# A change to a kernel

A Trainium2 kernel in raw Bass. Each change is traced through the code before it is run; then its result is given, and at the end why.

## The inputs

From the reference program:

~~~python
D_MODEL = 1024
BATCH = 1
SEQ = 256
DEPTH = 4
N_MIXERS = 3
D_FF = 2816
NORM_EPS = 1e-6
N_SUBLAYER_NORMS = 6
SWA_HEADS = 16
SWA_KV_HEADS = 4
SWA_GROUP = SWA_HEADS // SWA_KV_HEADS
SWA_HEAD_DIM = 64
SWA_WINDOW = 128
SWA_BLOCK = 128
GLA_HEADS = 4
GLA_DK = D_MODEL // 2
GLA_DV = D_MODEL
GLA_DK_HEAD = GLA_DK // GLA_HEADS
GLA_DV_HEAD = GLA_DV // GLA_HEADS
GLA_GATE_RANK = 16
GLA_GATE_TEMP = 16.0
GLA_CHUNK = 64
GLA_NORM_EPS = 1e-5
RWKV_HEAD_SIZE = 64
RWKV_HEADS = D_MODEL // RWKV_HEAD_SIZE
RWKV_DECAY_LORA = 64
RWKV_AAA_LORA = 64
RWKV_GATE_LORA = 160
RWKV_LNX_EPS = 64e-5
RWKV_N_SHIFT = 6
N_SWA_LAYERS = (DEPTH + 2) // 3
N_GLA_LAYERS = (DEPTH + 1) // 3
N_RWKV_LAYERS = DEPTH // 3
_first_inputs = first_inputs
_narrow_inputs = first_inputs
DEPTH_2 = 1
GRID_W = 64
DILATED_GROUPS = ((128, 1), (512, 4), (2048, 16))
N_GROUPS_A = len(DILATED_GROUPS)
HEADS_PER_GROUP_A = 8
HEAD_DIM_A = 64
N_HEADS_A = N_GROUPS_A * HEADS_PER_GROUP_A
BAND_BLK = 64
def setup_inputs(seed=0):
    out = dict(first_inputs(seed))
    for name, value in second_inputs(seed + 1).items():
        if name != "x":
            out[name + "_2"] = value
    return out
def setup_inputs(seed=0):
    import zlib
    import numpy as np
    out = dict(_drawn_inputs(seed))
    spreads = {}
    factors = {'ffn1_norm_2': 6.814,
     'mix_norm_2': 8.0,
     'b_gate_2': 42.023,
     'q_norm_2': 8.0,
     'k_norm_2': 8.0,
     'rel_bias_2': 4.531,
     'ffn2_norm_2': 7.075}
    for name, (base, spread) in spreads.items():
        noise = np.random.default_rng([zlib.crc32(name.encode()), seed]).standard_normal(out[name].shape)
        drawn = base * np.exp(spread * noise) if base else spread * noise
        out[name] = jnp.asarray(drawn.astype(out[name].dtype))
    for name, factor in factors.items():
        out[name] = (out[name] * factor).astype(out[name].dtype)
    return out
~~~

## The kernel

This version passes the check below. Parts that the changes do not touch are left out, as marked.

~~~python
import concourse.bass as bass
from concourse import mybir
from contextlib import ExitStack
F32 = mybir.dt.float32
U32 = mybir.dt.uint32
F32R = mybir.dt.float32r
ALU = mybir.AluOpType
ACT = mybir.ActivationFunctionType
AX = mybir.AxisListType.X
P = 128
SEQ = 256
NT = SEQ // P
D = 1024
KB = D // P
# ... lines 15 to 17 left out
RAW = 4
SPLIT = 2
IN_W = 2 * KB * P
SLOT = IN_W + D
ARRIVAL = 64
CH = 256
UNROLL = 4
WARM_NORM, WARM_BIAS, WARM_PLAIN, WARM_TOKENS = 13, 4, 3, 24
LOOPS = (FB - 2) // UNROLL - 1
MIX = 15518
class Stage:
# ... lines 29 to 35 stand in the diff
        self.evac, self.by, self.beside = evac, by, beside
        self.gate, self.up, self.down = gate, up, down
        self.post, self.pre, self.turn = post, pre, turn
        self.kb, self.src = kb, src
        self.items, self.max_blocks = items, max_blocks
# ... lines 41 to 47 stand in the diff
    def __init__(self, nc, mix, y, xh, xl, silu, hidden, ident, ones, sq_scratch, out_bank, gate_bank, turn_bank,
                 link, link_act, named, out_banks, emptied, high, low):
        self.out_banks, self.emptied, self.high, self.low = out_banks, emptied, high, low
        self.nc, self.mix, self.y, self.xh, self.xl = nc, mix, y, xh, xl
        self.silu, self.hidden, self.ident, self.ones, self.sq_scratch = silu, hidden, ident, ones, sq_scratch
        self.out_bank, self.gate_bank, self.turn_bank = out_bank, gate_bank, turn_bank
        self.link, self.link_act, self.named = link, link_act, named
class Chunk:
# ... lines 56 to 62 stand in the diff
def columns(w, lo, hi):
    v = w.rearrange("(k p) n -> p k n", p=P)
    return [Chunk(v.shape[1], min(CH, hi - c), [(0, v[:, :, c:min(c + CH, hi)])]) for c in range(lo, hi, CH)]
def half_rows(w):
    v = w.rearrange("(k p) n -> p k n", p=P)
# ... lines 68 to 71 left out
def along(ap, n):
    return ap.unsqueeze(2).to_broadcast([ap.shape[0], ap.shape[1], n])
def build(nc, io, out, stages):
    first = []
    u = 0
    for st in stages:
# ... lines 78 to 80 left out
    evac_at, at = {}, 0
    count = {}
    for s, st in enumerate(stages):
        st.at, st.u0 = s, first[s]
        st.e0 = at
        if st.kind == "proj" and st.dest == "gate":
            at += len([chunk for chunk in st.chunks if chunk.closes])
        st.nth = count.get(st.kind, 0)
        count[st.kind] = st.nth + 1
# ... lines 90 to 93 left out
    for st in crossings:
        st.turned0 = crossed
        crossed += st.turn
        st.post_gained = st.post is not None and st.post.norm
        gains[0] += st.post_gained
        gains[1] += st.pre is not None and not st.turn
        st.gains = tuple(gains)
        st.roots0 = tiles["post"] + tiles["pre"]
        tiles["post"] += NT * st.post_gained
        st.pre0 = tiles["pre"]
        tiles["pre"] += NT * (st.pre is not None)
    items = 0
    for st in stages:
# ... lines 107 to 110 left out
    for st in stages:
# ... lines 112 to 115 left out
    for st in stages:
# ... lines 117 to 120 left out
    with ctx:
# ... lines 122 to 125 left out
        raw = [sb(f"raw{i}", [P, SLOT]) for i in range(RAW)]
        high = [sb(f"high{i}", [P, SLOT], F32R) for i in range(SPLIT)]
        low = [sb(f"low{i}", [P, SLOT], F32R) for i in range(SPLIT)]
# ... lines 129 to 132 left out
        gain = [sb(f"gain{i}", [P, D]) for i in range(2)]
# ... lines 134 to 148 left out
        mix = sb("mix", [P, MIX])
        out_banks = ctx.enter_context(nc.psum_tensor("out_banks", [P, 4 * 512], F32))
# ... lines 151 to 154 left out
        arrived = [sem(f"weights_arrived{i}") for i in range(RAW)]
        high_ready = sem("high_ready")
        weights_split = sem("weights_split")
        weights_used = sem("weights_used")
        early_high = sem("early_high")
        early_low = sem("early_low")
        emptied = sem("emptied")
# ... lines 162 to 173 left out
        consts_loaded = sem("consts_loaded")
# ... lines 175 to 182 left out
        dve_link = sem("dve_link")
# ... lines 184 to 204 left out
        def passes(me, s):
# ... lines 206 to 210 left out
            if me == "pe" and then.kind == "proj" and then.x_wait is not None:
# ... lines 212 to 217 left out
        def tile_wait(eng, st, t):
# ... lines 219 to 223 left out
            else:
                eng.wait_ge(weights_used, last.u0 + last.units)
# ... lines 226 to 234 left out
        def split_early_pool(pool, st):
            u, w = st.u0 + 1, early_words(st)
            H, L = high[u % SPLIT][:, 0:w], low[u % SPLIT][:, 0:w]
            pool.wait_ge(arrived[u % RAW], ARRIVAL * (u // RAW + 1))
            pool.wait_ge(weights_used, st.u0)
            pool.wait_ge(y_ready, stages[st.at - 1].pre0 + NT)
            nc.gpsimd.tensor_copy(H, raw[u % RAW][:, 0:w]).then_inc(early_high, 1)
            pool.wait_ge(early_high, early_before(st) + 1)
            nc.gpsimd.tensor_tensor(L, raw[u % RAW][:, 0:w], H.bitcast(F32), ALU.subtract).then_inc(early_low, 1)
        def early_before(st):
            return len([x for x in stages[:st.at] if split_early(x)])
# ... lines 246 to 276 stand in the diff
            return min(words(st.u0 + 1), IN_W)
        def split_early_high(act, st):
            u, w = st.u0 + 1, early_words(st)
            act.wait_ge(arrived[u % RAW], ARRIVAL * (u // RAW + 1))
            if u >= 2 * SPLIT:
                act.wait_ge(weights_used, u - 2 * SPLIT + 1)
            nc.scalar.activation(high[u % SPLIT][:, 0:w], raw[u % RAW][:, 0:w], ACT.Copy).then_inc(early_high, 1)
        def split_early_low(dve, st):
            u, w = st.u0 + 1, early_words(st)
            dve.wait_ge(early_high, early_before(st) + 1)
            nc.vector.tensor_tensor(low[u % SPLIT][:, 0:w], raw[u % RAW][:, 0:w],
                                    high[u % SPLIT][:, 0:w].bitcast(F32), ALU.subtract).then_inc(early_low, 1)
        def load_unit(sp, u, parts, turn=0):
            if u >= RAW or not isinstance(turn, int):
                sp.wait_ge(weights_split, u - RAW + 1 + UNROLL * turn)
            for n, (dst, src) in enumerate(parts):
                last = n == len(parts) - 1
                sp.dma_start(dst, src).then_inc(arrived[u % RAW], ARRIVAL - 16 * (len(parts) - 1) if last else 16)
        def ffn_parts(st, q, at, down_at):
            slot = raw[(st.u0 + q) % RAW]
            parts = []
# ... lines 298 to 304 left out
        def x_wait(pe, st, k):
            before = stages[st.at - 1]
            if before.kind == "cross" and before.turn:
                pe.wait_ge(x_low, KB * before.turned0 + k + 1)
        def ffn_pe(pe, st):
            def unit(q, turn=0):
# ... lines 311 to 315 left out
                else:
                    pe.wait_ge(weights_split, u + 1 + UNROLL * turn)
                if q < FB:
                    if f + q >= 2:
                        pe.wait_ge(hidden_ready, f + q - 1 + UNROLL * turn)
                    for n in range(2):
                        for k in range(KB):
                            if q == 0 and n == 0:
                                x_wait(pe, st, k)
# ... lines 325 to 329 left out
                if q > 0:
                    pe.wait_ge(hidden_ready, f + q + UNROLL * turn)
                    if q == 1 and split_early(st):
                        pe.wait_ge(weights_split, u + 1)
# ... lines 334 to 344 left out
                    last.then_inc(weights_used, 1)
                else:
                    pe.drain().then_inc(weights_used, 1)
# ... lines 348 to 354 left out
        def ffn_act(act, st):
            def unit(q, turn=0):
                if q < FB:
# ... lines 358 to 364 left out
                    nc.scalar.activation(lows[:, :, :], halves[:, :, SEQ:2 * SEQ], ACT.Copy).then_inc(lows_copied, 1)
# ... lines 366 to 378 left out
        def ffn_dve(dve, st):
            def unit(q, turn=0):
                if q < FB:
# ... lines 382 to 389 left out
                    nc.vector.tensor_tensor(sums[:, :, :], lows[:, :, :], halves[:, :, 0:SEQ],
                                            ALU.add).then_inc(sums_ready, 1)
# ... lines 392 to 430 left out
        def proj_pe(pe, st):
            for c, chunk in enumerate(st.chunks):
                own_x = chunk.x or st.x
                ah, al = ([part[:, k, :] for k in range(KB)] for part in (xh, xl)) if own_x is None else own_x(env)
                u, kb, n = st.u0 + c, chunk.kb, chunk.n
# ... lines 436 to 512 left out
        def link(dve, ins):
            links[0] += 1
            ins.then_inc(dve_link, 1)
            dve.wait_ge(dve_link, links[0])
# ... lines 517 to 528 left out
        def squares_of(act, src, total, at=0):
            return nc.scalar.activation(sq_scratch[:, at:at + src.shape[-1]], src, ACT.Square, accum_out=total)
        def root_of(act, slot, scale, offset):
            nc.scalar.activation(root[:, slot:slot + 1], squares[:, slot:slot + 1], ACT.Sqrt, scale=scale * scale / D,
                                 bias=offset).then_inc(root_ready, 1)
        def cross_act(act, st):
# ... lines 535 to 559 left out
            if st.turn:
                act.wait_ge(columns_loaded[st.turned0 % 2], 16 * (st.turned0 // 2 + 1))
                for k in range(KB):
                    act.wait_ge(x_turned, KB // 2 * st.turned0 + k // 2 + 1)
                    nc.scalar.activation(xh[:, k, :], out_bank[k // 2][:, (k % 2) * SEQ:(k % 2 + 1) * SEQ], ACT.Copy,
                                         scale=gain_columns[st.turned0 % 2][:, k:k + 1]).then_inc(x_high, 1)
# ... lines 566 to 569 left out
        def cross_dve(dve, st):
# ... lines 571 to 575 left out
            def residual(t):
# ... lines 577 to 579 left out
                if st.post_gained:
                    dve.wait_ge(root_ready, roots + t + 1)
                    link(dve, v_.reciprocal(r, root[:, t:t + 1]))
                    ins = v_.scalar_tensor_tensor(h[:, t, :], y[:, t, :], r, h[:, t, :], ALU.mult, ALU.add)
                else:
                    tile_wait(dve, st, t)
                    ins = v_.scalar_tensor_tensor(h[:, t, :], out_banks[:, t * D:(t + 1) * D], post.scale, h[:, t, :], ALU.mult, ALU.add)
# ... lines 587 to 651 left out
        def cross_pe(pe, st):
            if tile_early(st):
                keep_warm(WARM_NORM + WARM_BIAS * (st.post_gained and st.post.bias is not None) if st.post_gained else WARM_PLAIN)
            for t in range(NT):
                pe.wait_ge(y_ready, st.pre0 + t + 1)
                for k in range(KB):
                    at = (k % 2) * SEQ + t * P
                    ins = nc.tensor.transpose(out_bank[k // 2][:, at:at + P], y[:, t, k * P:(k + 1) * P], ident[:, :])
                    if t == NT - 1 and k % 2 == 1:
                        ins.then_inc(x_turned, 1)
        def turn_act(act, st):
            for x, (t, g) in enumerate(turn_fills(st)):
                act.wait_ge(turned, st.fill0 + x + 1)
                nc.scalar.activation(xh[:, 4 * g:4 * g + 4, t * P:(t + 1) * P],
                                     turn_bank[x % 2][:, :].rearrange("p (k n) -> p k n", k=4), ACT.Copy).then_inc(turned_high, 1)
        def turn_dve(dve, st):
            for x, (t, g) in enumerate(turn_fills(st)):
                dve.wait_ge(turned_high, st.fill0 + x + 1)
                nc.vector.tensor_tensor(xl[:, 4 * g:4 * g + 4, t * P:(t + 1) * P],
                                        turn_bank[x % 2][:, :].rearrange("p (k n) -> p k n", k=4),
                                        xh[:, 4 * g:4 * g + 4, t * P:(t + 1) * P].bitcast(F32), ALU.subtract).then_inc(turned_low, 1)
# ... lines 673 to 707 left out
        def att_act(act, st):
            a0, n = st.first_item, st.items
            for step in range(n + 1):
                i = step
                if i < n:
# ... lines 713 to 721 left out
                    nc.scalar.activation(st.probs(i)[:, 0:it.keys], st.probs(i)[:, 0:it.keys], ACT.Exp,
                                         bias=st.negmax[:, i:i + 1], scale=st.scale,
# ... lines 724 to 735 left out
        def att_dve(dve, st):
            a0, n = st.first_item, st.items
            for step in range(n + 2):
                i = step
                if i < n:
# ... lines 741 to 756 left out
                    ins = nc.vector.tensor_reduce(nm, st.probs(i)[:, 0:it.keys], AX.X, ALU.max, negate=True)
                    if st.scale != 1.0:
                        link(dve, ins)
                        ins = nc.vector.tensor_scalar(nm, nm, st.scale, None, ALU.mult)
                    if st.sink is not None:
                        link(dve, ins)
                        ins = nc.vector.tensor_tensor(nm, nm, st.negsink(i), ALU.min)
                    ins.then_inc(att["max"], 1)
                i = step - 2
                if 0 <= i < n:
                    sm = st.sums[:, i:i + 1]
                    dve.wait_ge(att["values"], a0 + i + 1)
                    if st.sink is not None:
                        link(dve, nc.vector.tensor_tensor(sm, sm, st.sink_e[:, i:i + 1], ALU.add))
# ... lines 771 to 774 left out
        own_sems = {}
        def named(name):
            if name not in own_sems:
                own_sems[name] = sem(name)
# ... lines 779 to 785 stand in the diff
                st.setup(env, st)
            if st.kind == "cross" and st.post is not None and st.post.bias is not None:
                st.post.bias = st.post.bias(mix)
        final = y[:, :, :] if stages[-1].pre is not None else h[:, :, :]
        block = ctx.enter_context(nc.Block())
# ... lines 791 to 802 left out
        def _(pool):
            nc.gpsimd.memset(ones[:, :], 1.0).then_inc(ident_ready, 1)
            nc.gpsimd.memset(ln_eps[:, 0:1], EPS).then_inc(ident_ready, 1)
            nc.gpsimd.memset(ln_eps[:, 1:2], 4 * EPS).then_inc(ident_ready, 1)
            nc.gpsimd.memset(ident[:, :], 0.0).then_inc(ident_zero, 1)
            pool.wait_ge(ident_zero, 1)
            nc.gpsimd.affine_select(out=ident[:, :], in_=ident[:, :], compare_op=ALU.not_equal, fill=1.0,
                                    base=0, pattern=[[-1, P]], channel_multiplier=1).then_inc(ident_ready, 1)
# ... lines 811 to 816 stand in the diff
            act.wait_ge(ident_ready, 4)
            act.wait_ge(h_loaded, 16)
            n_loads = 0
            for s, st in enumerate(stages):
                if s and stages[s - 1].kind == "cross" and stages[s - 1] is not crossings[-1]:
                    load_gains(act, crossings[crossings.index(stages[s - 1]) + 1])
                for dst, src in st.loads if st.kind != "ffn" else []:
                    if dst == "halves":
                        dst = lambda mix: sq_scratch[:, 0:7 * P].rearrange("p (n s) -> p n s", n=7)
                    act.dma_start(dst(mix), src, allow_slow_non_contiguous=True).then_inc(consts_loaded, 16)
                {"load": lambda e, st: None, "ffn": ffn_act, "proj": proj_act, "cross": cross_act, "turn": turn_act, "attention": att_act,
                 "mixer": lambda e, st: st.act(env, e) if st.act else None}[st.kind](act, st)
                if st.loads:
                    n_loads += len(st.loads)
                    act.wait_ge(consts_loaded, 16 * n_loads)
# ... lines 832 to 855 left out
class Mix:
    def __init__(self, at=0):
        self.at = at
    def take(self, n, shape=None):
        lo = self.at
        self.at += n
        assert self.at <= MIX, self.at
        def place(mix, part=slice(0, P)):
# ... lines 864 to 870 left out
        self.scores, self.keys, self.bias, self.values, self.out = scores, keys, bias, values, out
SHARE = HEADS // KV
RING = 4
def swa(io, j, pre_gain, post_gain):
# ... lines 875 to 887 left out
    loads = [(bqk, io["c_swa_columns"][j]),
# ... lines 889 to 897 left out
    chunks = [k_chunks[0], q_chunks[0], v_chunks[0], q_chunks[1], k_chunks[1], q_chunks[2], q_chunks[3]]
    V_AT = 2
    Q_AT, K_AT = {1: 0, 3: 1, 5: 2, 6: 3}, {0: 0, 4: 1}
    READY = {0: 2, 1: 4, 2: 6, 3: 7}
    for c, bank in enumerate((1, 0, 1, 0, 0, 0, 0)):
        chunks[c].bank, chunks[c].feature_major = bank, c != V_AT
    def evac(e, c, bank, n):
        v_ = e.nc.vector
# ... lines 906 to 932 left out
    def beside_pe(e, pe, st, c, half):
# ... lines 934 to 1010 left out
    def beside_act(e, act, st, c):
        a0, s_ = stages[2].first_job, e.nc.scalar
# ... lines 1013 to 1068 left out
    def beside_dve(e, dve, st, c, emptied):
        a0, v_ = stages[2].first_job, e.nc.vector
# ... lines 1071 to 1144 left out
    stages = [Stage("pre", gain=pre_gain), Stage("turn", kb=KB),
              Stage("proj", chunks=chunks, dest="gate", evac=evac, by="dve", items=NT * KV, beside_pe=beside_pe,
                    beside_act=beside_act, beside_dve=beside_dve),
# ... lines 1148 to 1152 left out
    st = Stage("mixer", pe=pe, act=act, dve=dve)
    st.warm = warm
    return st
G_HEADS, G_DK, G_DV, G_RANK = 4, 128, 256, 16
# ... lines 1157 to 1159 left out
def gla(io, pre_gain, post_gain):
    w = io["gla_w_in"][0]
    QK, V = G_HEADS * G_DK, G_HEADS * G_DV
    m = Mix()
    qf, kf, b, z = (m.take(G_HEADS * SEQ, (G_HEADS, SEQ)) for _ in range(4))
    weights = z
# ... lines 1166 to 1168 left out
    scaled = [m.take(G_HEADS * SEQ, (G_HEADS, SEQ)) for _ in range(2)]
# ... lines 1170 to 1174 left out
    loads = [(masks, io["c_levels"]), (ng, spread(io["gla_norm_g"][0])),
             (bg, io["c_gla_columns"]),
             (lambda mix: w2(mix, rows), io["gla_w_gate2"][0])]
    Q_AT, K_AT, V_AT, GATE_AT, END = 1, 3, 5, 9, 13
    LEVELS = len(G_LEVELS)
    LAST_SET = LEVELS
    chunks = (columns(w, 2 * QK + 2 * V, 2 * QK + 2 * V + G_RANK) + columns(w, 0, 2 * QK)
              + columns(w, 2 * QK, 2 * QK + 2 * V))
    for c, chunk in enumerate(chunks):
        chunk.feature_major = c < V_AT
    def evac(e, c, bank, n):
# ... lines 1186 to 1188 left out
        if c < V_AT:
            dst, x, scale = (qf, c - Q_AT, G_DK ** -0.5) if c < K_AT else (kf, c - K_AT, 1.0)
# ... lines 1191 to 1197 left out
    def set_bank(e, s, part=None):
# ... lines 1199 to 1238 left out
    def beside_pe(e, pe, st, c, half):
# ... lines 1240 to 1256 left out
        if (c, half) in ((0, 0), (0, 1)):
            turn(e, pe, 2 + half)
    def high(e, hd):
# ... lines 1260 to 1270 left out
    def beside_act(e, act, st, c):
        s_ = e.nc.scalar
# ... lines 1273 to 1286 left out
        elif c == END - 1:
# ... lines 1288 to 1291 left out
            for hd in range(G_HEADS + 1):
                if hd < G_HEADS:
# ... lines 1294 to 1298 left out
                    s_.activation(rt(e.mix)[:, 2 * hd:2 * hd + 2], sq(e.mix)[:, 2 * hd:2 * hd + 2], ACT.Sqrt, scale=1.0 / G_DV,
                                  bias=eps(e.mix)).then_inc(e.named("gla_root"), 1)
# ... lines 1301 to 1303 left out
    def beside_dve(e, dve, st, c, emptied):
        v_ = e.nc.vector
# ... lines 1306 to 1311 left out
        def scale(l):
# ... lines 1313 to 1318 left out
        def add(s):
# ... lines 1320 to 1378 left out
    def low(e, dve, hd):
        dve.wait_ge(e.named("gla_high"), hd + 1)
        e.nc.vector.tensor_tensor(e.xl[:, 2 * hd:2 * hd + 2, :], e.turn_bank[hd % 2][:, :].rearrange("p (n s) -> p n s", n=2),
                         e.xh[:, 2 * hd:2 * hd + 2, :].bitcast(F32), ALU.subtract).then_inc(e.named("gla_low"), 1)
# ... lines 1383 to 1386 left out
    stages = [Stage("pre", gain=pre_gain), Stage("turn", kb=KB),
              Stage("proj", chunks=chunks, dest="gate", by="act", evac=evac, beside_pe=beside_pe, beside_act=beside_act,
                    beside_dve=beside_dve),
              Stage("proj", chunks=half_rows(io["gla_w_o"][0]), feature_major=False, dest="out", evac=None, x_wait=turned_wait,
                    flows=True, beside_pe=out_pe, beside_act=out_act, beside_dve=out_dve),
# ... lines 1392 to 1398 left out
R_HEADS, R_HD = 16, 64
R_PAIRS = R_HEADS // 2
# ... lines 1401 to 1414 left out
def rwkv(io, pre_gain, post_gain):
    SH = (R_PAIRS, SEQ)
# ... lines 1417 to 1419 left out
    dx, af = R1, R1
# ... lines 1421 to 1425 left out
    core = m.at
    lora, wa = m.take(D), m.take(SEQ)
    m = Mix(core)
    T1 = m.take(R_PAIRS * SEQ, SH)
    EP = m.take(2 * R_PAIRS * (P + 1), (2 * R_PAIRS, P + 1))
# ... lines 1431 to 1447 left out
    columns_of, one_ka = m.take(11 * KB), m.take(KB)
    mu = inner.take(6 * KB, (6, KB))
    w0, a0, k_k, k_a, r_k = (inner.take(KB) for _ in range(5))
    kcm, nkcm, gamma, tail = m.take(16, (R_PAIRS, NT)), m.take(16, (R_PAIRS, NT)), m.take(8), m.take(8)
# ... lines 1452 to 1457 left out
    loads = [(order, io["c_order"]), (pairs, io["c_pairs"]), (same, io["c_same"]), (sel_wide, io["c_sel"])]
# ... lines 1459 to 1463 left out
    U_AT, D_AT, K_AT, R_AT, V_AT, END = 0, 2, 4, 8, 12, 16
    R_I, W_I, K_I, V_I, A_I, G_I = range(6)
    GR = 160
    def rows(a):
        return a.rearrange("(k p) n -> p k n", p=P)
    def half(h):
        return slice(4 * h, 4 * h + 4)
    def tail_of(parts, h):
        return parts[h][:, IN_W:SLOT].rearrange("p (k s) -> p k s", k=4)
# ... lines 1473 to 1476 left out
    def rate(e, c):
        return e.raw[2 + c // 4][:, IN_W + c % 4 * SEQ:IN_W + (c % 4 + 1) * SEQ]
    def first_x(e):
        return [e.xh[:, k, :] for k in range(KB)], [e.xl[:, k, :] for k in range(KB)]
    def second_x(e):
        return tails(e.high), tails(e.low)
    def high_part(e, place, h):
        return e.xh[:, half(h), :] if place == 0 else tail_of(e.high, h)
    def low_part(e, place, h):
        return e.xl[:, half(h), :] if place == 0 else tail_of(e.low, h)
# ... lines 1487 to 1493 stand in the diff
        g_.spills = True
# ... lines 1495 to 1502 stand in the diff
        out = columns(io["rwkv_w_rkv"][0, n], 0, D)
        for chunk in out:
            chunk.x = second_x if place else first_x
        out[0].waits = parts_wait(i)
        return out
    chunks = low_rank(False) + low_rank(True) + full(1, 1, 0) + full(2, 0, 1) + full(3, 2, 0)
    for c, chunk in enumerate(chunks):
        chunk.feature_major = c < V_AT
    def closed(st, c):
        return st.e0 + len([x for x in chunks[:c + 1] if x.closes])
# ... lines 1513 to 1519 left out
    A = lambda e: e.y[:, :, :].rearrange("p t d -> p (t d)").rearrange("p (k s) -> p k s", k=KB)
# ... lines 1521 to 1524 left out
    def beside_pe(e, pe, st, c, x):
# ... lines 1526 to 1531 left out
        if (c, x) == (K_AT, 0):
            pe.wait_ge(e.emptied, closed(st, D_AT))
# ... lines 1534 to 1541 left out
        elif (c, x) == (R_AT, 1):
            pe.wait_ge(e.named("rw_sigmoid"), 2)
            lora_products(1)
        elif (c, x) == (R_AT + 3, 0):
            pe.wait_ge(e.named("rw_norms"), 1)
            pe.wait_ge(e.named("rw_sigmoid"), 4)
# ... lines 1548 to 1550 left out
        elif (c, x) == (V_AT + 2, 0):
            pe.wait_ge(e.named("rw_kr"), 1)
# ... lines 1553 to 1557 left out
    def beside_act(e, act, st, c):
        s_ = e.nc.scalar
        def high(n, src, place, h):
            act.wait_ge(e.named("rw_formed"), 2 * n + h + 1)
            s_.activation(high_part(e, place, h), src(e.mix)[:, half(h), :], ACT.Copy).then_inc(e.named("rw_high"), 1)
        def keys(x):
            act.wait_ge(e.emptied, closed(st, K_AT + x))
# ... lines 1565 to 1567 left out
            s_.activation(rf(e.mix)[:, 2 * x:2 * x + 2, :], A(e)[:, 2 * x:2 * x + 2, :], ACT.Square).then_inc(e.named("rw_squares"), 1)
        def sigmoid(part, h):
            act.wait_ge(e.named("rw_lora"), part + 1)
            for n in range(4 * h, 4 * h + 4):
                dst, bias = (sw, w0) if part == 0 else (rate, a0)
                last = s_.activation(dst(e, n), decay_banks(e, n), ACT.Sigmoid, bias=bias(e.mix)[:, n:n + 1])
            last.then_inc(e.named("rw_sigmoid"), 1)
        def rises(h):
            act.wait_ge(e.named("rw_scanned"), 1)
            for n in range(4 * h, 4 * h + 4):
                for t in range(NT):
                    last = s_.activation(sw(e, n)[:, t * P:(t + 1) * P], EP(e.mix)[:, n * NT + t, 1:P + 1], ACT.Exp, scale=KAPPA,
# ... lines 1580 to 1597 stand in the diff
            for h in range(2):
                high(0, dx, 1, h)
        elif c == D_AT:
            act.wait_ge(e.used, st.u0 + c + 1)
            s_.activation(wa(e.mix, slice(0, R_HD)), e.gate_bank[0][0:R_HD, 0:SEQ], ACT.Tanh)
            s_.activation(wa(e.mix, slice(R_HD, P)), e.gate_bank[0][R_HD:P, 0:SEQ], ACT.Copy).then_inc(e.emptied, 1)
        elif c == D_AT + 1:
            for h in range(2):
                high(1, blended, 0, h)
            act.wait_ge(e.used, st.u0 + c + 1)
            s_.activation(e.silu[:, :], e.gate_bank[1][:, 0:SEQ], ACT.Sigmoid)
            s_.activation(e.hidden[0:GR - P, :], e.turn_bank[1][0:GR - P, 0:SEQ], ACT.Sigmoid).then_inc(e.emptied, 1)
        elif K_AT <= c < R_AT:
            keys(c - K_AT)
            if c == K_AT + 1:
                for h in range(2):
                    high(2, blended, 1, h)
            elif c > K_AT + 1:
                sigmoid(0, c - K_AT - 2)
        elif c == R_AT:
            for h in range(2):
                high(3, blended, 0, h)
# ... lines 1620 to 1637 stand in the diff
            dve.wait_ge(e.named("rw_high"), 2 * n + h + 1)
            v_.tensor_tensor(low_part(e, place, h), src(e.mix)[:, half(h), :], high_part(e, place, h).bitcast(F32),
                             ALU.subtract).then_inc(e.named("rw_low"), 1)
        def blend(n, i):
            if n > 1:
                dve.wait_ge(e.named("rw_low"), 2 * n)
            for h in range(2):
                for k in range(4 * h, 4 * h + 4):
                    last = v_.scalar_tensor_tensor(blended(e.mix)[:, k, :], dx(e.mix)[:, k, :], mu(e.mix)[:, i, k:k + 1],
                                                   uf(e.mix)[:, k, :], ALU.mult, ALU.add)
                last.then_inc(e.named("rw_formed"), 1)
        def scan(h):
            dve.wait_ge(e.named("rw_sigmoid"), h + 1)
            for n in range(4 * h, 4 * h + 4):
                for t in range(NT):
                    last = v_.tensor_tensor_scan(EP(e.mix)[:, n * NT + t, 1:P + 1], e.ones[:, :], sw(e, n)[:, t * P:(t + 1) * P],
                                                 0.0, ALU.mult, ALU.add)
            e.link(dve, last)
            if h == 1:
# ... lines 1657 to 1662 stand in the diff
            u, d = uf(e.mix), dx(e.mix)
            v_.tensor_scalar(one_ka(e.mix), k_a(e.mix), -1.0, 1.0, ALU.mult, ALU.add)
            v_.tensor_copy(spread_(e).rearrange("p (h d) -> p h d", d=R_HD), along(e.ident[0:R_HEADS, 0:R_HEADS], R_HD))
            for h in range(2):
                dve.wait_ge(e.named("rw_copied"), h + 1)
                v_.tensor_tensor(d[:, half(h), 1:SEQ], u[:, half(h), 0:SEQ - 1], u[:, half(h), 1:SEQ], ALU.subtract)
                v_.tensor_scalar(d[:, half(h), 0:1], u[:, half(h), 0:1], -1.0, None, ALU.mult).then_inc(e.named("rw_formed"), 1)
            for h in range(2):
                low(0, dx, 1, h)
# ... lines 1672 to 1683 left out
        elif (c, emptied) == (R_AT, False):
            scan(0)
        elif (c, emptied) == (R_AT + 1, False):
            for h in range(2):
                low(3, blended, 0, h)
            scan(1)
        elif (c, emptied) == (R_AT + 2, False):
            dve.wait_ge(e.named("rw_root"), 1)
# ... lines 1692 to 1725 stand in the diff
    NL = len(R_LEVELS) - 1
    def state(e, q):
        return same(e.mix, slice(R_HD * q, R_HD * q + R_HD))[:, 0:R_HD]
    def core_pe(e, pe):
        t_, mix, S = e.nc.tensor, e.mix, e.named
        rows_ = [slice(R_HD * q, R_HD * q + R_HD) for q in range(2)]
# ... lines 1732 to 1736 left out
        def factors(c):
            if c >= 2:
                pe.wait_ge(S("rw_stored"), NT * (c - 1))
            for b in range(2):
                for q in range(2):
                    for t in range(NT):
                        lo, hi = slice(t * P, (t + 1) * P), slice((2 + t) * P, (3 + t) * P)
# ... lines 1744 to 1824 left out
    def core_act(e, act):
        mix, S, copy = e.mix, e.named, e.nc.scalar.activation
        def hop(c, n):
            t = n // 3
            if n % 3 == 0:
                if t == 0:
                    act.wait_ge(S("rw_bk"), c + 1)
                    copy(bk(mix), e.out_bank[3][:, P:3 * P].rearrange("p (t s) -> p t s", t=2), ACT.Copy).then_inc(S("rw_bk_copied"), 1)
# ... lines 1833 to 1836 left out
                copy(rhs(mix)[:, 1, :], e.out_bank[1][:, 0:R_HD], ACT.Copy).then_inc(S("rw_rhs_copied"), 1)
            elif n % 3 == 1:
                act.wait_ge(S("rw_u"), NT * c + t + 1)
                copy(rhs(mix), e.out_bank[2][:, 0:P].rearrange("p (q d) -> p q d", q=2), ACT.Copy).then_inc(S("rw_u_copied"), 1)
# ... lines 1841 to 1845 left out
        for c in range(R_PAIRS + 1):
            for n in range(NL):
                for q in range(2 if c < R_PAIRS else 0):
                    act.wait_ge(S("rw_mx"), (c * NL + n) * 2 + q + 1)
                    copy(Z(mix)[:, 2 * q:2 * q + 2, :], e.gate_bank[q][:, 0:2 * P].rearrange("p (t s) -> p t s", t=2),
                         ACT.Copy).then_inc(S("rw_mx_copied"), 1)
                if c > 0:
                    hop(c - 1, n)
    def core_dve(e, dve):
        mix, S, vv = e.mix, e.named, e.nc.vector
# ... lines 1856 to 1862 left out
        for c in range(R_PAIRS + 1):
            if c < R_PAIRS:
# ... lines 1865 to 1876 left out
                for q in range(2):
                    x2 = XX(mix)[:, 4 * q:4 * q + 4, :]
                    vv.tensor_tensor(x2, x2, e.ident[:, :].unsqueeze(1).to_broadcast([P, 4, P]),
                                     ALU.add).then_inc(S("rw_joined"), 1)
# ... lines 1881 to 1889 left out
            for n in range(NL):
# ... lines 1891 to 1894 left out
                for q in range(2 if c < R_PAIRS else 0):
# ... lines 1896 to 1901 left out
                    else:
# ... lines 1903 to 1905 left out
                        vv.tensor_tensor(XT(mix)[:, us, :], xx[:, us, 1, :], tb[:, :, 1, :], ALU.add).then_inc(S("rw_joined"), 1)
# ... lines 1907 to 1951 left out
    def after_step():
        s = step(dve=mean_dve, warm=21)
        s.loads = [(g2a, io["rwkv_g2"][0, 0:P, :]), (lambda mix: g2b(mix, slice(0, 32)), io["rwkv_g2"][0, P:GR, :]),
                   (lnx_g, spread(io["rwkv_lnx_g"][0])), (lnx_b, spread(io["rwkv_lnx_b"][0]))]
# ... lines 1956 to 1962 stand in the diff
              Stage("post", gain=post_gain, norm=True, scale=1.0, bias=None)]
    return loads, stages
GRID_W = 64
DILATED = ((128, 1), (512, 4), (2048, 16))
# ... lines 1967 to 1969 left out
B_HEADS, B_KV, B_HD = 8, 2, 128
# ... lines 1971 to 1974 left out
CLASS = SEQ // CLASSES
# ... lines 1976 to 2004 left out
def hybrid(io):
    w = io["w_in_2"][0]
    A_QK = A_HEADS * A_HD
# ... lines 2008 to 2026 left out
    after = Mix()
# ... lines 2028 to 2033 left out
    loads = [(lambda mix: onehot(mix, rowsB), io["c_onehot"]),
# ... lines 2035 to 2040 left out
    ROT_AT, VB_AT, Q_AT, K_AT, V_AT, GATE_AT, END = 0, 5, 6, 12, 18, 24, 32
    chunks = (columns(w, o1, o2) + columns(w, o2, o3) + columns(w, 0, A_QK) + columns(w, A_QK, 2 * A_QK)
              + columns(w, 2 * A_QK, o1) + columns(w, o3, o3 + 2 * D))
    for c, chunk in enumerate(chunks):
        chunk.feature_major = Q_AT <= c < V_AT
        chunk.by = "dve" if c >= GATE_AT else "act"
        chunk.bank = 0 if c >= GATE_AT else None
    low, upper = slice(0, CLASS), slice(CLASS, P)
    def gates(e, t, branch):
        return e.raw[2 * t + branch][:, IN_W:SLOT]
    def v_staged(e, t, g, part=slice(0, P)):
        return e.raw[2 * t + 1][part, IN_W + (g - 1) * A_PER * A_HD:IN_W + g * A_PER * A_HD]
    def far_bias(e, part=slice(0, P)):
# ... lines 2054 to 2057 left out
    def probs(e, x, part=slice(0, P)):
# ... lines 2059 to 2061 left out
    def tails(parts, n=KB):
# ... lines 2063 to 2126 left out
    def b_exps_act(e, act, x):
        act.wait_ge(e.named("b_max"), x + 1)
        for a in range(B_SHARE):
            n = B_SHARE * x + a
            last = e.nc.scalar.activation(probs_b[x](e.mix)[:, a, :],
                                          e.out_bank[2 * (x % 2) + a // 2][:, a % 2 * SEQ:(a % 2 + 1) * SEQ], ACT.Exp,
                                          bias=negmax_b(e.mix)[:, n:n + 1], scale=B_HD ** -0.5,
# ... lines 2134 to 2150 left out
        v_ = e.nc.vector
# ... lines 2152 to 2154 left out
        e.link(dve, v_.tensor_reduce(nm, src, AX.X, ALU.max, negate=True))
        v_.tensor_scalar(nm, nm, B_HD ** -0.5, None, ALU.mult).then_inc(e.named("b_max"), 1)
    def b_normed_dve(e, dve, x):
        v_ = e.nc.vector
# ... lines 2159 to 2172 left out
    def beside_pe(e, pe, st, c, half):
# ... lines 2174 to 2267 left out
    def beside_sp(e, sp, st, c):
# ... lines 2269 to 2291 left out
        elif c in (V_AT + 7, V_AT + 8):
# ... lines 2293 to 2306 left out
        s_ = e.nc.scalar
# ... lines 2308 to 2340 left out
        at = 2 * (c - GATE_AT)
# ... lines 2342 to 2360 left out
        v_ = e.nc.vector
# ... lines 2362 to 2556 left out
    stages = [Stage("pre", gain=io["mix_norm_2"][0], columns=io["c_gains"][13]), Stage("turn", kb=KB),
              Stage("proj", chunks=chunks, dest="gate", evac=evac, by="act", beside_pe=beside_pe, beside_act=beside_act,
                    beside_dve=beside_dve, beside_sp=beside_sp),
              back("w_branch_a_2", dest="gate", evac=evac_a, by="dve", beside_pe=branch_a_pe, beside_act=branch_a_act,
                   beside_dve=branch_a_dve, x=lambda e: (tails(e.high, 4), tails(e.low, 4)), x_wait=branch_a_wait),
              back("w_branch_b_2", dest="gate", evac=evac_b, by="dve", beside_pe=branch_b_pe, beside_act=branch_b_act,
# ... lines 2563 to 2566 left out
    for chunk in stages[3].chunks:
        chunk.bank = 0
    return loads, stages
def network(io, only=None):
    st = []
    def ffn(gate, up, down, loads=()):
        return Stage("ffn", gate=gate, up=up, down=down, loads=list(loads))
    def first_ffn(l, i, loads=()):
# ... lines 2575 to 2578 left out
    def second_ffn(n, loads=()):
# ... lines 2580 to 2609 left out
        if stages[n].kind not in ("post", "pre"):
# ... lines 2611 to 2649 left out
def kernel(**inputs):
# ... lines 2651 to 2659 left out
    for name in inputs:
        a = _np.ascontiguousarray(inputs[name])
        arrays[f"in_{name}_dram"] = a
        io[name] = nc.dram_tensor(f"in_{name}_dram", a.shape, _mybir.dt.from_np(a.dtype), kind="ExternalInput").ap()
    out = nc.dram_tensor("out_0_dram", _OUTS[0][0], F32, kind="ExternalOutput").ap()
    io["t_near"] = nc.dram_tensor("t_near", (A_PER, NEAR_COPIES, NEAR), F32, kind="Internal").ap()
    io["t_far"] = nc.dram_tensor("t_far", (A_HEADS - A_PER, FAR_COPIES, FAR), F32, kind="Internal").ap()
# ... lines 2667 to 2669 left out
~~~

## The check

Each version is built for the chip and then run in the instruction-level simulator with its race detector on. The run must end, and the outputs must be finite and agree with the reference within bounds. A version can fail by a data race, a semaphore race, a deadlock, NaN or inf, wrong values, a read of memory that it has not written, or a refusal by the build. The simulator fills memory that was never written with NaN and refuses most reads of bytes that still belong to an earlier tile.

## Change 1, to the kernel above

~~~diff
--- before.py
+++ after.py
@@ -29,7 +29,8 @@
     def __init__(self, kind, gain=None, norm=False, scale=1.0, bias=None, chunks=(), feature_major=False, dest=None,
                  evac=None, by=None, beside=None, loads=(), gate=None, up=None, down=None, kb=KB, src=None,
                  items=0, max_blocks=0, setup=None, post=None, pre=None, turn=False, pe=None, act=None, dve=None,
-                 columns=None, beside_pe=None, beside_act=None, beside_dve=None, beside_sp=None, x=None, x_wait=None, flows=False):
+                 columns=None, beside_pe=None, beside_act=None, beside_dve=None, beside_sp=None, x=None, x_wait=None, flows=False,
+                 beside_pool=None):
         self.kind, self.loads, self.setup = kind, list(loads), setup
         self.gain, self.norm, self.scale, self.bias = gain, norm, scale, bias
         self.chunks, self.feature_major, self.dest = chunks, feature_major, dest
@@ -41,7 +42,7 @@
         self.pe, self.act, self.dve = pe, act, dve
         self.columns = columns
         self.beside_pe, self.beside_act, self.beside_dve, self.beside_sp = beside_pe, beside_act, beside_dve, beside_sp
-        self.x, self.x_wait, self.flows = x, x_wait, flows
+        self.x, self.x_wait, self.flows, self.beside_pool = x, x_wait, flows, beside_pool
         self.warm = 0
         self.units = FB + 1 if kind == "ffn" else len(chunks)
 class Env:
@@ -56,7 +57,7 @@
     def __init__(self, kb, n, parts, feature_major=None, bank=None, evac=None, k0=0, half=None):
         self.kb, self.n, self.parts = kb, n, parts
         self.k0, self.half = k0, half
-        self.x, self.waits, self.scales = None, None, None
+        self.x, self.waits, self.scaled = None, None, None
         self.opens, self.closes, self.spills = True, True, False
         self.feature_major, self.bank, self.evac = feature_major, bank, evac
         self.by = None
@@ -246,31 +247,18 @@
         def follower(st):
             then = stages[st.at + 2] if st.at + 2 < len(stages) else None
             return then if then is not None and split_early(then) else None
-        def scaled_parts(u):
+        def chunk_of(u):
             st = stage_of(u)
-            chunk = st.chunks[u - st.u0] if st.kind == "proj" else None
-            if chunk is None or chunk.scales is None:
-                return []
-            return [(k * chunk.n + lo, k * chunk.n + hi, column(mix)[:, k:k + 1])
-                    for k in range(chunk.kb) for lo, hi, column in chunk.scales]
+            return st.chunks[u - st.u0] if st.kind == "proj" else None
         def split_high(act, u, w, turn=0, lo=0, count=1):
             act.wait_ge(arrived[u % RAW], ARRIVAL * (u // RAW + 1) + ARRIVAL * turn)
             if u >= SPLIT:
                 act.wait_ge(weights_used, u - SPLIT + 1 + UNROLL * turn)
-            for at, to, column in scaled_parts(u):
-                ins = nc.scalar.activation(high[u % SPLIT][:, at:to], raw[u % RAW][:, at:to], ACT.Copy, scale=column)
-            if scaled_parts(u):
-                ins.then_inc(high_ready, count)
-                return
+            if chunk_of(u) is not None and chunk_of(u).scaled is not None:
+                act.wait_ge(named("rw_scaled"), chunk_of(u).scaled)
             nc.scalar.activation(high[u % SPLIT][:, lo:w], raw[u % RAW][:, lo:w], ACT.Copy).then_inc(high_ready, count)
         def split_low(dve, u, w, turn=0, lo=0, count=1):
             dve.wait_ge(high_ready, u + 1 + UNROLL * turn)
-            for at, to, column in scaled_parts(u):
-                ins = nc.vector.scalar_tensor_tensor(low[u % SPLIT][:, at:to], raw[u % RAW][:, at:to], column,
-                                                     high[u % SPLIT][:, at:to].bitcast(F32), ALU.mult, ALU.subtract)
-            if scaled_parts(u):
-                ins.then_inc(weights_split, count)
-                return
             nc.vector.tensor_tensor(low[u % SPLIT][:, lo:w], raw[u % RAW][:, lo:w],
                                     high[u % SPLIT][:, lo:w].bitcast(F32), ALU.subtract).then_inc(weights_split, count)
         def early_words(st):
@@ -779,7 +767,8 @@
             return own_sems[name]
         env = Env(nc, mix, y, xh, xl, silu, hidden, ident, ones, sq_scratch, out_bank, gate_bank, turn_bank,
                   link, link_act, named, out_banks, emptied, high, low)
-        env.raw, env.gain, env.used = raw, gain, weights_used
+        env.raw, env.gain, env.used, env.arrived = raw, gain, weights_used, arrived
+        env.x_wait = x_wait
         env.columns = lambda st: gain_columns[stages[st.at - 1].turned0 % 2]
         for st in stages:
             if st.setup is not None:
@@ -811,6 +800,9 @@
             for st in stages:
                 if early_by_pool(st):
                     split_early_pool(pool, st)
+                if st.beside_pool is not None:
+                    pool.wait_ge(consts_loaded, 16 * len([load for x in stages[:st.at] for load in x.loads]))
+                    st.beside_pool(env, pool, st)
         @block.scalar
         def _(act):
             load_gains(act, crossings[0])
@@ -1487,7 +1479,6 @@
     def parts_wait(n):
         return lambda e, pe, k: pe.wait_ge(e.named("rw_low"), 2 * n + k // 4 + 1)
     w1, a1, g1 = (rows(io[n][0]) for n in ("rwkv_w1", "rwkv_a1", "rwkv_g1"))
-    mu_of = lambda i: (lambda mix: mu(mix)[:, i, :])
     def low_rank(scaled):
         wa_ = Chunk(KB, P, [(0, w1), (R_HD, a1)])
         g_ = Chunk(KB, GR, [(0, g1)])
@@ -1495,8 +1486,7 @@
         for chunk in (wa_, g_):
             chunk.opens, chunk.closes, chunk.by = not scaled, scaled, "beside"
         if scaled:
-            wa_.scales = [(0, R_HD, mu_of(W_I)), (R_HD, P, mu_of(A_I))]
-            g_.scales = [(0, GR, mu_of(G_I))]
+            wa_.scaled, g_.scaled = 1, 2
             wa_.x, g_.x, wa_.waits = second_x, second_x, parts_wait(0)
         return [wa_, g_]
     def full(i, n, place):
@@ -1580,18 +1570,21 @@
                                          bias=nkcm(e.mix)[:, n, t:t + 1])
             last.then_inc(e.named("rw_rises"), 1)
         def falls(h):
-            act.wait_ge(e.named("rw_rises"), 2)
+            act.wait_ge(e.named("rw_rises"), h + 1)
             for n in range(4 * h, 4 * h + 4):
                 for t in range(NT):
                     sums = EP(e.mix)[:, n * NT + t, 1:P + 1]
                     last = s_.activation(sums, sums, ACT.Exp, scale=-KAPPA, bias=kcm(e.mix)[:, n, t:t + 1])
+            ct_half = slice(4 * NT * h, 4 * NT * (h + 1))
+            last = s_.activation(EP(e.mix)[:, ct_half, 0], kcm(e.mix).rearrange("p c t -> p (c t)")[:, ct_half], ACT.Exp)
             if h == 1:
-                s_.activation(EP(e.mix)[:, :, 0], kcm(e.mix).rearrange("p c t -> p (c t)"), ACT.Exp)
                 last = s_.activation(tail(e.mix), nkcm(e.mix)[:, :, 1], ACT.Exp)
             last.then_inc(e.named("rw_falls"), 1)
         if c == 0:
             for h in range(2):
                 for k in range(4 * h, 4 * h + 4):
+                    if k % 2 == 0:
+                        e.x_wait(act, st, k + 1)
                     last = s_.activation(uf(e.mix)[:, k, :], e.out_bank[k // 2][:, (k % 2) * SEQ:(k % 2 + 1) * SEQ], ACT.Copy,
                                          scale=e.columns(st)[:, k:k + 1])
                 last.then_inc(e.named("rw_copied"), 1)
@@ -1620,18 +1613,14 @@
             sigmoid(1, 0)
         elif c == R_AT + 1:
             sigmoid(1, 1)
+        elif c == R_AT + 2:
             act.wait_ge(e.named("rw_sums"), 1)
             s_.activation(norm(e), e.turn_bank[0][0:R_HEADS, 0:SEQ], ACT.Sqrt).then_inc(e.named("rw_root"), 1)
-        elif c == R_AT + 2:
-            act.wait_ge(e.named("rw_sigmoid"), 4)
-            for n in range(KB):
-                last = s_.activation(T1(e.mix)[:, n, :], rate(e, n), ACT.Identity, scale=k_a(e.mix)[:, n:n + 1],
-                                     bias=one_ka(e.mix)[:, n:n + 1])
-            last.then_inc(e.named("rw_t1"), 1)
-        elif c in (R_AT + 3, V_AT):
-            rises(c - R_AT - 3)
-        elif c in (V_AT + 1, V_AT + 2):
-            falls(c - V_AT - 1)
+            rises(0)
+        elif c == R_AT + 3:
+            rises(1)
+        elif c in (V_AT, V_AT + 1):
+            falls(c - V_AT)
     def beside_dve(e, dve, st, c, emptied):
         v_ = e.nc.vector
         def low(n, src, place, h):
@@ -1657,6 +1646,17 @@
                 cm = EP(e.mix).rearrange("p (c t) s -> p c t s", t=NT)[:, :, :, MID + 1]
                 v_.tensor_scalar(kcm(e.mix), cm, KAPPA, None, ALU.mult)
                 v_.tensor_scalar(nkcm(e.mix), cm, -KAPPA, None, ALU.mult).then_inc(e.named("rw_scanned"), 1)
+        def keys_raised(h):
+            dve.wait_ge(e.named("rw_rises"), h + 1)
+            v_.tensor_tensor(af(e.mix)[:, half(h), :], tail_of(e.raw, 2 + h), tail_of(e.raw, h), ALU.mult)
+        def keys_scaled(h):
+            v_.tensor_tensor(k[:, half(h), :], k[:, half(h), :], tail_of(e.raw, h), ALU.mult)
+        def fallen(h):
+            dve.wait_ge(e.named("rw_falls"), h + 1)
+            cts = slice(4 * NT * h, 4 * NT * (h + 1))
+            a_, r_ = ct(A(e)[:, half(h), :]), ct(r[:, half(h), :])
+            v_.scalar_tensor_tensor(a_, a_, -1.0, EP(e.mix)[:, cts, 0:P], ALU.mult, ALU.mult)
+            v_.tensor_tensor(r_, r_, EP(e.mix)[:, cts, 1:P + 1], ALU.mult)
         k, r = kf(e.mix), rf(e.mix)
         ct = lambda ap: ap.rearrange("p c (t s) -> p (c t) s", t=NT)
         if (c, emptied) == (0, False):
@@ -1692,34 +1692,46 @@
             e.link(dve, v_.tensor_scalar(norm(e), norm(e), 1e-12, None, ALU.max))
             v_.reciprocal(norm(e), norm(e)).then_inc(e.named("rw_norms"), 1)
             v_.tensor_tensor(sel_r(e.mix), along(r_k(e.mix), 2), sel(e.mix).unsqueeze(1).to_broadcast([P, R_PAIRS, 2]), ALU.mult)
+            dve.wait_ge(e.named("rw_sigmoid"), 4)
+            for n in range(KB):
+                last = v_.tensor_scalar(T1(e.mix)[:, n, :], rate(e, n), k_a(e.mix)[:, n:n + 1], one_ka(e.mix)[:, n:n + 1],
+                                        ALU.mult, ALU.add)
+            e.link(dve, last)
+            v_.tensor_tensor(k, k, T1(e.mix), ALU.mult)
         elif (c, emptied) == (R_AT + 3, True):
             dve.wait_ge(e.named("rw_norms_spread"), 1)
             for b in range(4):
                 kk2 = A(e)[:, 2 * b:2 * b + 2, :]
                 last = v_.tensor_tensor(kk2, kk2, e.out_bank[b][:, :].rearrange("p (k s) -> p k s", k=2), ALU.mult)
             e.link(dve, last)
+            for h in range(2):
+                v_.tensor_tensor(tail_of(e.raw, 2 + h), tail_of(e.raw, 2 + h), A(e)[:, half(h), :], ALU.mult)
         elif (c, emptied) == (V_AT, False):
-            dve.wait_ge(e.named("rw_t1"), 1)
-            e.link(dve, v_.tensor_tensor(k, k, T1(e.mix), ALU.mult))
             dve.wait_ge(e.emptied, closed(st, R_AT + 3))
             v_.tensor_tensor(T1(e.mix), k, r, ALU.mult).then_inc(e.named("rw_kr"), 1)
+            keys_raised(0)
         elif (c, emptied) == (V_AT + 1, False):
+            dve.wait_ge(e.named("rw_kr"), 1)
+            keys_scaled(0)
+            keys_raised(1)
+            keys_scaled(1)
+        elif (c, emptied) == (V_AT + 2, False):
             for h in range(2):
-                last = v_.tensor_tensor(tail_of(e.raw, 2 + h), tail_of(e.raw, 2 + h), A(e)[:, half(h), :], ALU.mult)
-            e.link(dve, last)
-        elif (c, emptied) == (V_AT + 2, False):
-            dve.wait_ge(e.named("rw_rises"), 2)
-            for h in range(2):
-                v_.tensor_tensor(af(e.mix)[:, half(h), :], tail_of(e.raw, 2 + h), tail_of(e.raw, h), ALU.mult)
-                v_.tensor_tensor(k[:, half(h), :], k[:, half(h), :], tail_of(e.raw, h), ALU.mult)
+                fallen(h)
         elif (c, emptied) == (V_AT + 3, False):
-            dve.wait_ge(e.named("rw_falls"), 2)
             dve.wait_ge(e.named("rw_bonus"), 1)
             v_.tensor_copy(bonus(e.mix), e.turn_bank[0][:, 0:NT * R_HEADS].rearrange("p (t h) -> p t h", t=NT))
             v_.tensor_tensor(gamma(e.mix), EP(e.mix).rearrange("p (c t) s -> p c t s", t=NT)[:, :, 0, P], tail(e.mix), ALU.mult)
-            v_.scalar_tensor_tensor(ct(A(e)), ct(A(e)), -1.0, EP(e.mix)[:, :, 0:P], ALU.mult, ALU.mult)
-            v_.tensor_tensor(ct(r), ct(r), EP(e.mix)[:, :, 1:P + 1], ALU.mult)
             dve.wait_ge(e.named("rw_halves"), 16)
+    def beside_pool(e, pool, st):
+        for n, (width, parts) in enumerate(((P, [(0, R_HD, W_I), (R_HD, P, A_I)]), (GR, [(0, GR, G_I)]))):
+            u = st.u0 + D_AT + n
+            pool.wait_ge(e.arrived[u % RAW], ARRIVAL * (u // RAW + 1))
+            weights = e.raw[u % RAW][:, 0:KB * width].rearrange("p (k n) -> p k n", k=KB)
+            for lo, hi, i in parts:
+                part = weights[:, :, lo:hi]
+                last = e.nc.gpsimd.tensor_tensor(part, part, along(mu(e.mix)[:, i, :], hi - lo), ALU.mult)
+            last.then_inc(e.named("rw_scaled"), 1)
     def beside_sp(e, sp, st, c):
         if c == D_AT + 2:
             sp.dma_start(halves(e), io["c_halves"]).then_inc(e.named("rw_halves"), 16)
@@ -1956,7 +1968,7 @@
         return s
     stages = [Stage("pre", gain=pre_gain), Stage("turn", kb=KB),
               Stage("proj", chunks=chunks, dest="gate", by="act", evac=evac, beside_pe=beside_pe, beside_act=beside_act,
-                    beside_dve=beside_dve, beside_sp=beside_sp),
+                    beside_dve=beside_dve, beside_sp=beside_sp, beside_pool=beside_pool, flows=True),
               step(core_pe, core_act, core_dve), after_step(), step(g_pe, root_act, affine_dve), step(dve=gate_dve, warm=15),
               Stage("turn", kb=KB, src=result),
               Stage("proj", chunks=half_rows(io["rwkv_w_o"][0]), feature_major=False, dest="out", evac=None),
~~~

### Trace

1. Hunks in order.
- Stage gains `beside_pool`; Chunk renames `scales` to `scaled`.
- The scaled split paths go. `split_high` gains a wait on `rw_scaled`, and `split_low` always subtracts.
- Env gains `arrived` and `x_wait`. The pool loop waits `consts_loaded` and calls `beside_pool`.
- `low_rank` sets `scaled` to 1 and 2.
- `falls(h)` waits `rw_rises` h + 1 and writes EP column 0 by halves. The c == 0 copies gain an x wait.
- The ScalarE schedule moves: root and `rises(0)` at R_AT + 2, `rises(1)` at R_AT + 3, `falls` at V_AT and V_AT + 1. T1 leaves ScalarE.
- VectorE gains `keys_raised`, `keys_scaled` and `fallen`. T1 and the k product move to R_AT + 2, the raw-tail product to R_AT + 3, and two links disappear.
- `beside_pool` multiplies weights in raw. The proj stage gets `beside_pool` and `flows=True`.

2. Can the weights be split before GpSimd has scaled them? For D_AT = 2, u = u0 + 2, GpSimd waits `arrived[u % RAW]` at ARRIVAL·(u//RAW + 1) and multiplies columns 0:64, then 64:128. The second multiply increments `rw_scaled` to 1. For D_AT + 1 it multiplies 160 columns and increments to 2. `split_high` waits 1 and 2 respectively, and `split_low` waits `high_ready`, so both splits read scaled words. A reload of the slot waits `weights_split`. Width 8·160 = 1280 lies inside IN_W = 2048, clear of the tails. The operands are SBUF F32 with shape [P, 8, n], and no PSUM is involved, which GpSimd could not reach. Closed by `act.wait_ge(named("rw_scaled"), chunk_of(u).scaled)`.

3. Who loads `mu` before GpSimd reads it? The wait counts every load of `stages[:st.at]`. ScalarE waits `16 * n_loads` at the end of each stage with loads, and the next shown loads belong to `after_step`, behind this stage on ScalarE's queue. Later DMAs cannot fill the count early. The load line of `mu` itself is left out.

4. Are the c == 0 copies ordered after the transposes? At k = 0, `e.x_wait(act, st, 1)` asks `x_low` for KB·turned0 + 2; at k = 6 it asks for +8. That covers each pair of blocks in `out_bank[k // 2]`. The effect of `flows` lies in omitted lines.

5. ScalarE: `rises(0)` reads EP columns 1:129 of pairs 0 to 3 and increments `rw_rises` to 1. `falls(0)` then overwrites those columns after waiting 1, and `falls(1)` waits 2. Column 0 is written by halves: cts 0:8, then 8:16. The scan does not write column 0. Each half's EP is read by `fallen(h)` after `rw_falls` h + 1. Nothing reads a half early in the printed lines.

6. Does the moved root make a cycle? ScalarE at R_AT + 2 waits `rw_sums`, writes norm and increments `rw_root`; VectorE at R_AT + 2 waits for it. `rises(0)` needs `rw_scanned`, which VectorE issues at R_AT + 1. The wait on `rw_sigmoid` 4 is met by `sigmoid(1, 1)` at R_AT + 1. TensorE first needs `rw_norms` at (R_AT + 3, 0). No cycle appears in these.

7. VectorE on k and T1. At R_AT + 2 eight `tensor_scalar` write T1, `e.link(dve, last)` waits for completion, and k *= T1 has no link of its own. At (R_AT + 3, True) four products on A are issued and the last is linked. VectorE is strict FIFO, so that link also covers k *= T1. At V_AT, `T1 = k * r` reads a finished k.

8. VectorE on the raw tails. After that link, at (R_AT + 3, True):
`v_.tensor_tensor(tail_of(e.raw, 2 + h), tail_of(e.raw, 2 + h), A(e)[:, half(h), :], ALU.mult)` writes `raw[2]`'s tail for h = 0 and `raw[3]`'s for h = 1. Neither carries an increment. The old code followed this pair with `e.link(dve, last)`; that link is removed.

The next printed VectorE block is (V_AT, False). It waits `emptied` for R_AT + 3, issues `T1 = k * r` with `then_inc(rw_kr)`, and calls `keys_raised(0)`. That waits `rw_rises` 1 and reads `tail_of(e.raw, 2)`. Does either wait imply that the product on `raw[2]` has completed?
- `emptied` for R_AT + 3 comes from the evacuation of that chunk, which in the printed lines consumes nothing of the product.
- `rw_rises` 1 comes from `rises(0)` at R_AT + 2. It depends on `rw_scanned`, issued at R_AT + 1, before the product.
- `rw_kr` would cover it, since its instruction comes later on the same FIFO, but VectorE first waits on it at V_AT + 1, after `keys_raised(0)`.

So `keys_raised(0)` reads `raw[2]`'s tail with no semaphore behind its write. The Trainium skill's VectorE page says the pipeline DRAIN is no data-visibility fence and a same-engine read after a write needs ordering. It also reports that one intervening VectorE op removed the staleness on the chip, so stale values are unlikely with at least two between; that measurement does not create the ordering a race detector asks for.

9. Could a split between the blocks supply the order? `split_low` waits `high_ready`, whose ScalarE side waits `weights_used` of unit u − 2. That chain reaches back to an older `split_low`, issued before the tail products unless the omitted proj loop places things differently. Those lines are left out; the printed ones do not close the access.

10. The other new VectorE accesses. At V_AT + 1, the wait on `rw_kr` puts both tail products and the read of k behind it, so `keys_scaled(0)`, `keys_raised(1)` and `keys_scaled(1)` are covered, with `rw_rises` 2 before the second half. `fallen` overwrites A and r after `rw_kr`, which covers the earlier reads by the tail products and by `T1 = k * r`. `keys_raised` writes af, the same place as dx; the last shown readers of dx are blends whose completion the `rw_formed`, `rw_high`, `rw_low` exchange carries. All four are legal SBUF products.

11. Weighing. The GpSimd scaling, the half-wise `falls` and the moved root hold on the printed lines. The access left open is the read of `tail_of(e.raw, 2)` in `keys_raised(0)` after its unlinked product: the arithmetic would probably be right, but a race detector is likely to report it. The residual doubt is an ordering wait in the omitted proj loop. The forecast is a data race on the `raw[2]` tail at V_AT.

Verdict before the run: it fails with a data race (chance of passing: 36 in 100).

### Result

The version failed with a data race.

~~~text
RaceCondition: Single-core race (core 0)
READ(raw2) without proper synchronization with prior op WRITE(raw2) which is DVE instruction #995, but this READ is only synchronized with DVE instructions through #994.
Prior Instruction I-6373 : DVE TensorTensor wait:S[dve_link]>=94 out=[dt.float32@raw2_set+2048:[[3072, 128], [1, 1024]]] in=[dt.float32@raw2_set+2048:[[3072, 128], [1, 1024]], dt.float32@y_set:[[2048, 128], [1, 1024]]] op=AluOpType.mult 
Current Instruction I-6380 : DVE TensorTensor wait:S[rw_rises]>=1 out=[dt.float32@mix_set+2048:[[15518, 128], [1, 1024]]] in=[dt.float32@raw2_set+2048:[[3072, 128], [1, 1024]], dt.float32@raw0_set+2048:[[3072, 128], [1, 1024]]] op=AluOpType.mult 
~~~

## Trying a fix

Step 8 found it: I-6373, DVE #995, is the h = 0 tail product on `raw[2]`, and I-6380 is `keys_raised(0)`, ordered only through #994. Waiting for `rw_kr` there covers both products by queue order; step 10's other accesses already have that wait.

~~~diff
--- before.py
+++ after.py
@@ -1710,4 +1710,5 @@
             dve.wait_ge(e.emptied, closed(st, R_AT + 3))
             v_.tensor_tensor(T1(e.mix), k, r, ALU.mult).then_inc(e.named("rw_kr"), 1)
+            dve.wait_ge(e.named("rw_kr"), 1)
             keys_raised(0)
         elif (c, emptied) == (V_AT + 1, False):
~~~

`rw_kr` is raised once, by `T1 = k * r`, which VectorE issues after #995 and just before the new wait, so the wait completes and orders the `raw[2]` read. No count changes, and the repeated wait at V_AT + 1 stays harmless. The risk is a second fault hidden by the first: the earlier write of `af`, `fallen` a chunk sooner, or an effect of `flows=True` in lines left out. Chance of passing: 80 in 100.

The patched version passed the check.

The pass confirms that waiting for `rw_kr` before `keys_raised(0)` orders the read, and that no second fault hid behind it; it says nothing of a chip, where the patched version was not run. This is a cure. It gives up issuing `keys_raised(0)` before `T1 = k * r` has finished, and makes the wait at V_AT + 1 redundant. Moving `keys_raised(0)` behind that wait would also mend it.

## Why change 1 failed

The rule is in the message and in the Trainium skill's VectorE page: queue order does not make a same-engine read-after-write safe. Before the change, the old (V_AT + 1, False) block ended with `e.link(dve, last)`, which protected this data. That page also measured that one intervening VectorE op removed the staleness, and at least two stand between here, the h = 1 tail product and the `rw_kr` product, so harm on a chip is unclear.

The trace in hindsight. The forecast was right. Step 8 decided it. The result settles step 9's doubt: no omitted `split_low` wait ordered the pair. Steps 2, 5, 6, 7 and 10 hold as far as the passing run shows. Steps 3 and 4 rested partly on left-out lines (the load of `mu`, the effect of `flows`); the pass of the patched version shows that the simulator accepts both.

To carry over. When VectorE work is moved to another slot and loses its `link`, find for each moved write the first later read on the same engine, and check that a wait standing before that read is met only after the write.
